# A change to a kernel

A Trainium2 kernel in Tile for eight cores. Each change is traced through the code before it is run; then its result is given, and at the end why.

## The inputs

From the reference program:

~~~python
D_MODEL = 1024
BATCH = 1
SEQ = 2048
DEPTH = 1
CHUNK = 64
CONV_WIDTH = 3
D_CONV = D_MODEL
HEAD_DIM = 64
N_HEADS = D_MODEL // HEAD_DIM
D_RWKV = N_HEADS * HEAD_DIM
DECAY_RANK = 64
AAA_RANK = 64
VMIX_RANK = 32
GATE_RANK = 128
N_EXPERTS = 32
N_GROUPS = 8
EXPERTS_PER_GROUP = N_EXPERTS // N_GROUPS
TOP_K = 2
D_EXPERT = 512
M_BLK = 128
NORM_EPS = 1e-6
LN_X_EPS = 64e-5
N_PLAIN = 3 * D_CONV + 2 * D_MODEL
N_SHIFT = 3 * D_RWKV + DECAY_RANK + AAA_RANK + GATE_RANK
N_IN = N_PLAIN + N_SHIFT
kernel_name = 'hybrid_conv_rwkv7_grouped_moe_trunk'
_drawn_inputs = setup_float32
def setup_float32(seed: int = 0) -> dict:
    key = jax.random.key(0)
    ks = jax.random.split(key, 32)
    f32 = jnp.float32
    nrm = lambda k, shape, scale: jax.random.normal(k, shape, f32) * scale
    inv = lambda n: float(n) ** -0.5
    return {
        'x': nrm(ks[0], (BATCH, SEQ, D_MODEL), 1.0),
        'c': nrm(ks[1], (BATCH, D_MODEL), 1.0),
        'w_ada': nrm(ks[2], (DEPTH, D_MODEL, 6 * D_MODEL), 0.5 * inv(D_MODEL)),
        'b_ada': nrm(ks[3], (DEPTH, 6 * D_MODEL), 0.01),
        'norm1_gain': 1.0 + nrm(ks[4], (DEPTH, D_MODEL), 0.05),
        'norm2_gain': 1.0 + nrm(ks[5], (DEPTH, D_MODEL), 0.05),
        'w_in': nrm(ks[6], (DEPTH, D_MODEL, N_IN), inv(D_MODEL)),
        'token_mu': jax.random.uniform(ks[7], (DEPTH, N_SHIFT), f32),
        'conv_w': nrm(ks[8], (DEPTH, CONV_WIDTH, D_CONV), inv(CONV_WIDTH)),
        'w0': jnp.linspace(-6.0, -1.0, D_RWKV, dtype=f32)[None, :] + nrm(ks[9], (DEPTH, D_RWKV), 0.1),
        'decay_up': nrm(ks[10], (DEPTH, DECAY_RANK, D_RWKV), 0.1 * inv(DECAY_RANK)),
        'a0': nrm(ks[11], (DEPTH, D_RWKV), 0.1),
        'aaa_up': nrm(ks[12], (DEPTH, AAA_RANK, D_RWKV), 0.5 * inv(AAA_RANK)),
        'gate_up': nrm(ks[13], (DEPTH, GATE_RANK, D_RWKV), inv(GATE_RANK)),
        'k_k': 0.85 + nrm(ks[14], (DEPTH, D_RWKV), 0.05),
        'k_a': 1.0 + nrm(ks[15], (DEPTH, D_RWKV), 0.05),
        'r_k': nrm(ks[16], (DEPTH, N_HEADS, HEAD_DIM), 0.1),
        'ln_x_w': 1.0 + nrm(ks[17], (DEPTH, D_RWKV), 0.05),
        'ln_x_b': nrm(ks[18], (DEPTH, D_RWKV), 0.01),
        'vmix_down': nrm(ks[19], (DEPTH - 1, D_MODEL, VMIX_RANK), inv(D_MODEL)),
        'vmix_up': nrm(ks[20], (DEPTH - 1, VMIX_RANK, D_RWKV), inv(VMIX_RANK)),
        'v0': nrm(ks[21], (DEPTH - 1, D_RWKV), 0.1),
        'w_out': nrm(ks[22], (DEPTH, D_MODEL, D_MODEL), inv(D_MODEL)),
        'w_router': nrm(ks[23], (D_MODEL, N_EXPERTS), inv(D_MODEL)),
        'router_bias': nrm(ks[24], (N_EXPERTS,), 0.01),
        'w_expert_in': nrm(ks[25], (DEPTH, N_EXPERTS, D_MODEL, 2 * D_EXPERT), inv(D_MODEL)),
        'w_expert_out': nrm(ks[26], (DEPTH, N_EXPERTS, D_EXPERT, D_MODEL), inv(D_EXPERT)),
        'final_gain': 1.0 + nrm(ks[27], (D_MODEL,), 0.05),
    }
def setup_float32(seed=0):
    import zlib
    import numpy as np
    out = dict(_drawn_inputs(seed))
    spreads = {}
    factors = {'decay_up': 8.0,
     'a0': 4.535,
     'k_k': 4.097,
     'k_a': 3.375,
     'ln_x_w': 3.959,
     'ln_x_b': 34.188}
    for name, (base, spread) in spreads.items():
        noise = np.random.default_rng([zlib.crc32(name.encode()), seed]).standard_normal(out[name].shape)
        drawn = base * np.exp(spread * noise) if base else spread * noise
        out[name] = __import__('jax').numpy.asarray(drawn.astype(out[name].dtype))
    for name, factor in factors.items():
        out[name] = (out[name] * factor).astype(out[name].dtype)
    return out
def setup_inputs():
    return {k: jnp.asarray(v).astype(jnp.bfloat16) for k, v in setup_float32(0).items()}
~~~

## The kernel

This version passes the check below. Parts that the changes do not touch are left out, as marked.

~~~python
import ml_dtypes
import numpy as np
import concourse.bass as bass
from concourse import mybir
from concourse.libnrt import PhysicalAddress, get_dma_mask_from_physical, logical_to_physical_core_id
F32 = mybir.dt.float32
BF = mybir.dt.bfloat16
I32 = mybir.dt.int32
U32 = mybir.dt.uint32
A = mybir.AluOpType
AF = mybir.ActivationFunctionType
AX = mybir.AxisListType
PS = bass.MemoryType.PSUM
DRAM = bass.MemoryType.DRAM
ALL = ("core_a", "core_b", "hbm")
S = 2048
D = 1024
LEVELS = (2, 4, 8, 16, 32, 64)
NT = 4
T = 128
NBS = 13
NB = 23
# ... lines 23 to 60 left out
DEBUG = None
def kernel(tc, ins, outs):
    nc = tc.nc
    V, SC, PE, G, SY = nc.vector, nc.scalar, nc.tensor, nc.gpsimd, nc.sync
    pid = nc.partition_id()
    out = outs[0]
    def act(o, i, f, bias=None, scale=None, accum=None):
        kw = {}
        if bias is not None:
            kw["bias"] = bias
        if scale is not None:
            kw["scale"] = scale
        if accum is not None:
            kw["accum_out"] = accum
        return SC.activation(o, i, f, **kw)
    def after(one, other):
        tc.add_manual_dep(one.ins, other.ins.name, mybir.DependencyInfo(mybir.DependencyClass.NoSync, mybir.DependencyReason.DATA),
                          reason="issue order")
    from contextlib import ExitStack
    es = ExitStack()
    with es:
        const = es.enter_context(tc.tile_pool(name="const", bufs=1))
        dram = es.enter_context(tc.tile_pool(name="dram", bufs=1, space=DRAM))
        carr, coff = _consts()
        NCON = carr.shape[1]
        ctab = nc.inline_tensor(carr)
        def C(k):
            o, n = coff[k]
            return cb[:, o:o + n]
        cc_ = const.tile([128, 8], BF, name="cc_")
        SY.dma_start(out=cc_[:], in_=ins["c"][0].rearrange("(k p) -> p k", p=128), allow_slow_non_contiguous=True)
        ada = const.tile([128, 48], F32, name="ada")
        scol = const.tile([128, 5, 8], BF, name="scol")
        s1 = const.tile([128, 8], F32, name="s1")
        merged = const.tile([128, 8, 4, 64], BF, name="merged")
        wp = es.enter_context(tc.tile_pool(name="wp", bufs=1))
        wei = wp.tile([128, 8, 4096], BF, name="wei")
# ... lines 98 to 102 left out
        def load_wei(g):
            for u in range(2):
                SY.dma_start(out=weiv[:, g, :, u * 256:(u + 1) * 256],
                             in_=wsi[bass.ds(pid % 4, 1), g, :, :, bass.ds((pid // 4) * 256 + u * 512, 256)].rearrange("e p k n -> (e p) k n"))
        h_es = ExitStack()
        hp = h_es.enter_context(tc.tile_pool(name="hp", bufs=1))
        win = wp.tile([128, 8, 8, 128], BF, name="win")
        wout = win[:].rearrange("p s k n -> p s (k n)")
        lall = hp.tile([128, 8, 2, 256], BF, name="lall")
        i_es = ExitStack()
        ip = i_es.enter_context(tc.tile_pool(name="init", bufs=1))
        ips = i_es.enter_context(tc.tile_pool(name="ips", bufs=2, space=PS))
        wlo = ip.tile([128, 8, 256], BF, name="wlo")
        wada = ip.tile([128, 8, 768], BF, name="wada")
        for kh in range(2):
            SY.dma_start(out=wada[:, kh * 4:kh * 4 + 4, :], in_=ins["w_ada"][0, kh * 512:(kh + 1) * 512, :].rearrange("(k p) n -> p k n", p=128))
        xown = const.tile([128, 2, D], BF, name="xown")
        for q in range(4):
            SY.dma_start(out=xown[(q % 2) * 64:(q % 2) * 64 + 64, q // 2, :], in_=ins["x"][0, bass.ds(pid * 64 + q * 512, 64), :])
        cb = const.tile([128, NCON], BF, name="cb")
        SY.dma_start(out=cb[:], in_=ctab[:, :])
        bada = ip.tile([128, 6], BF, name="bada")
        SY.dma_start(out=bada[:], in_=ins["b_ada"][0].rearrange("(j p) -> p j", p=128), allow_slow_non_contiguous=True)
        gn = const.tile([128, 2, 8], BF, name="gn")
        SY.dma_start(out=gn[:, 0, :], in_=ins["norm1_gain"][0].rearrange("(k p) -> p k", p=128), allow_slow_non_contiguous=True)
        pc = const.tile([128, 24], BF, name="pc")
        PCN = ["cw0", "cw1", "cw2", "w0", "a0", "kk", "ka", "rk", "lnw", "lnb", "mur", "muk", "muv", "mul1", "mul2"]
        def pcol(n, w=1):
            j = PCN.index(n)
            return pc[:, j:j + w]
# ... lines 133 to 135 left out
        for n, k in (("kk", "k_k"), ("w0", "w0"), ("a0", "a0"), ("ka", "k_a"), ("lnw", "ln_x_w"), ("lnb", "ln_x_b")):
            SY.dma_start(out=pcol(n), in_=ins[k][0, :].unsqueeze(1))
        wi = ins["w_in"][0].rearrange("(k p) n -> p k n", p=128)
        SY.dma_start(out=wlo[:], in_=wi[:, :, 8192:8448])
        def load_win(s):
            SY.dma_start(out=win[:, s], in_=wi[:, :, bass.ds(pid * 128 + s * 1024, 128)])
        for s in (6,):
            load_win(s)
        upd = const.tile([128, 128], BF, name="upd")
        upa = const.tile([128, 128], BF, name="upa")
        upg = const.tile([128, 128], BF, name="upg")
# ... lines 147 to 149 left out
        SY.dma_start(out=upa[64:128, :], in_=ins["aaa_up"][0])
        SY.dma_start(out=pcol("rk"), in_=ins["r_k"][0].flatten().unsqueeze(1))
        SY.dma_start(out=pcol("cw0", 3), in_=ins["conv_w"][0].rearrange("j p -> p j"), allow_slow_non_contiguous=True)
        SY.dma_start(out=upg[:], in_=ins["gate_up"][0])
        load_win(5)
        cf = ip.tile([128, 8], F32, name="cf")
        ct = ip.tile([128, 8], F32, name="ct")
        cond = ip.tile([128, 8], BF, name="cond")
# ... lines 158 to 160 left out
        pa = ips.tile([128, 512], F32, name="pa", tag="pi")
# ... lines 162 to 164 left out
        adal = const.tile([128, 6], F32, name="adal")
# ... lines 166 to 170 left out
        ss = ip.tile([128, 2], F32, name="ss")
        rst = ip.tile([128, 2], F32, name="rst")
        xs = ip.tile([128, 2, D], BF, name="xs")
        eps6 = const.tile([128, 1], F32, name="eps6")
        V.memset(eps6[:], 1e-6)
        for j in range(2):
            jk = ip.tile([128, D], BF, name="jk", tag="jk%d" % j)
# ... lines 178 to 184 left out
        for j in range(2):
            V.tensor_scalar(xs[:, j, :], xown[:, j, :], rst[:, j:j + 1], None, A.mult)
            pt = ips.tile([128, 8, 128], BF, name="pt", tag="pt")
# ... lines 188 to 196 left out
        lown = hp.tile([128, 2, 256], BF, name="lown")
        for m in range(2):
            pl_ = ips.tile([128, 256], F32, name="pl_", tag="pi")
# ... lines 200 to 216 left out
        pf = const.tile([128, 24], F32, name="pf")
        after(V.tensor_copy(pf[:, 0:15], pc[:, 0:15]), hlast)
        def P(n):
            j = PCN.index(n)
            return pf[:, j:j + 1]
        pd = const.tile([128, 12], F32, name="pd")
# ... lines 223 to 227 left out
        fgc = const.tile([128, 8], BF, name="fgc")
        SY.dma_start(out=fgc[:], in_=ins["final_gain"][:].rearrange("(k p) -> p k", p=128), allow_slow_non_contiguous=True)
        rbias_b = const.tile([128, 32], BF, name="rbias_b")
        SY.dma_start(out=rbias_b[:], in_=ins["router_bias"][:].unsqueeze(0).to_broadcast([128, 32]))
        rbias = const.tile([128, 32], F32, name="rbias")
        wr_b = const.tile([128, 8, 32], BF, name="wr_b")
        SY.dma_start(out=wr_b[:], in_=ins["w_router"][:, :].rearrange("(k p) e -> p k e", p=128))
        i_es.close()
        rowd = dram.tile([5, D], BF, name="rowd")
        zrow = const.tile([128, 512], BF, name="zrow")
        G.tensor_scalar(zrow[:], wei[:, 3, 0:512], 0.0, None, A.mult)
        ytok = dram.tile([S, D], BF, name="ytok")
        yv = ytok[:].rearrange("(a p) d -> p a d", p=128)
        for a_ in range(2):
            SY.dma_start(out=yv[:, :, a_ * 512:(a_ + 1) * 512], in_=zrow[:].unsqueeze(1).to_broadcast([128, 16, 512]))
        eoh = const.tile([128, 4], F32, name="eoh")
        etab = nc.inline_tensor(np.concatenate([np.eye(4), np.eye(4)], 0).astype(np.float32))
        SY.dma_start(out=eoh[:], in_=etab[bass.ds(pid, 1), :].to_broadcast([128, 4]))
        for g in range(4, 8):
            G.tensor_copy(wei[:, g, 0:4096:256], zrow[:, 0:16])
# ... lines 248 to 291 left out
            def split():
                for hh in range(2):
                    hs = slice(hh * 512, (hh + 1) * 512)
                    G.tensor_copy(xp[0][:, hs], x1h[hh])
                    G.tensor_tensor(xp[1][:, hs], x1h[hh], xp[0][:, hs], A.subtract)
            return logits, split
        lgr = const.tile([128, 2, 32], F32, name="lgr")
        st2 = const.tile([128, 2, 8], F32, name="st2")
# ... lines 300 to 306 left out
        hall = dram.tile([S, D], BF, name="hall")
        halls = [hall[j * 1024:(j + 1) * 1024, :] for j in range(2)]
        mview = merged[:].rearrange("p s (j q) t -> p j s (q t)", j=2)
        with tc.tile_pool(name="per", bufs=1) as per, tc.tile_pool(name="w2", bufs=2) as w2, tc.tile_pool(name="w3", bufs=3) as w3, \
                tc.tile_pool(name="w1", bufs=1) as w1, \
                tc.tile_pool(name="mm", bufs=2, space=PS) as mmp, tc.tile_pool(name="wk", bufs=3, space=PS) as wkp, tc.tile_pool(name="cvp", bufs=2, space=PS) as cvp, \
                tc.tile_pool(name="trp", bufs=1, space=PS) as trp:
            smask = per.tile([128, 512], F32, name="smask")
# ... lines 315 to 318 left out
            for q in range(2):
                e_ = per.tile([128, 4, 129], F32, name="eLb%d" % q)
                G.memset(e_[:, :, 0:1], 1.0)
                eLb.append(e_)
            NSB = 6
            Sbd = [per.tile([128, 128], BF, name="Sbd%d" % q) for q in range(NSB)]
            V.memset(Sbd[0][:], 0.0)
            cars = {n: per.tile([128, 1], BF, name="car_%s" % n) for n in ("r", "k", "v", "l1", "l2")}
            u = per.tile([128, 514], BF, name="ub")
            mixk = per.tile([128, S], BF, name="mixk")
            kka = per.tile([128, S], BF, name="kka")
            dcw = per.tile([128, 3, 128], BF, name="dcw")
            for j in range(3):
                V.tensor_scalar(dcw[:, j, :], C("ident"), P("cw%d" % j), None, A.mult)
            bdrk = per.tile([128, 128], BF, name="bdrk")
            V.tensor_scalar(bdrk[:], C("bd"), P("rk"), None, A.mult)
            eps5 = per.tile([128, 1], F32, name="eps5")
            V.memset(eps5[:], 64e-5)
            upgh = per.tile([128, 128], BF, name="upgh")
            V.tensor_scalar(upgh[:], upg[:], 0.5, None, A.mult)
            pgb = mmp.tile([128, 512], F32, name="pgb", tag="mm")
            PE.matmul(pgb[:, 0:1], upgh[:], C("one")[:, 0:1], start=True, stop=True)
            gbias = per.tile([128, 1], F32, name="gbias")
            V.tensor_copy(gbias[:], pgb[:, 0:1])
            kah = per.tile([128, 2], F32, name="kah")
            V.tensor_scalar(kah[:, 0:1], P("ka"), 0.5, None, A.mult)
            V.tensor_scalar(kah[:, 1:2], P("ka"), -0.5, 1.0, A.mult, A.add)
            def bt(pool, n, shape=(128, 512), dt=BF):
                return pool.tile(list(shape), dt, name=n, tag=n)
            def proj(i, lhs, pool=None):
                ps = (pool or mmp).tile([128, 512], F32, name="pj", tag="mm" if pool is None else "cv")
                for k in range(8):
                    PE.matmul(ps[:], lhs(k), hTv[:, i, k], start=(k == 0), stop=(k == 7))
                return ps
# ... lines 353 to 356 left out
            for q in range(2):
                b_ = per.tile([128, 2, 512], BF, name="Bz%d" % q)
                k_ = per.tile([128, 2, 512], BF, name="Kz%d" % q)
# ... lines 360 to 364 left out
            for lst, n in ((Vz, "Vz"), (Wz, "Wz"), (Uz, "Uz")):
                z = per.tile([128, 4, 3, 64], BF, name=n)
                G.memset(z[:, :, 1, :], 0.0)
                lst += [z, z]
            YI = {}
            for b in LEVELS:
                YI[b] = per.tile([128, 8, 128], BF, name="YI%d" % b)
                for hf in range(2):
                    G.tensor_copy(YI[b][:, hf * 4:hf * 4 + 4, :], C("ident").unsqueeze(1).to_broadcast([128, 4, 128]))
            def carry(t, i, w):
                if i:
                    G.tensor_copy(t[:, 0:w], t[:, 512:512 + w])
            def shifted(i, n, lhs, mi, omi, m):
                ps = proj(i, lhs)
                rw = bt(w2, "rw", (128, 513))
                G.tensor_copy(rw[:, 0:1], cars[n][:])
                act(rw[:, 1:513], ps[:], AF.Identity, scale=P(mi))
                G.tensor_copy(cars[n][:], rw[:, 512:513])
                V.scalar_tensor_tensor(m, ps[:], pd[:, 3 + omi:4 + omi], rw[:, 0:512], A.mult, A.add)
            def do_kk(i):
# ... lines 385 to 390 left out
                pz = mmp.tile([128, 512], F32, name="pz", tag="mm")
# ... lines 392 to 396 left out
            def shiftl(i, m, mi, omi, o):
                n = "l%d" % (m + 1)
                src = lall[:, :, m, i * 64:(i + 1) * 64]
                rw = bt(w1, "rwg", (128, 513)) if m else bt(w2, "rw", (128, 513))
                G.tensor_copy(rw[:, 0:1], cars[n][:])
                act(rw[:, 1:513].rearrange("p (r t) -> p r t", r=8), src, AF.Identity, scale=P(mi))
                G.tensor_copy(cars[n][:], rw[:, 512:513])
                V.scalar_tensor_tensor(o.rearrange("p (r t) -> p r t", r=8), src, pd[:, 3 + omi:4 + omi], rw[:, 0:512].rearrange("p (r t) -> p r t", r=8), A.mult, A.add)
            def seg(i, s):
                return proj(i, lambda k: win[:, s, k, :], cvp)
            sidx = [0]
            st_ = {}
            ycs = [per.tile([128, 512], BF, name="yc%d" % q) for q in range(2)]
            ggs = [per.tile([128, 512], BF, name="gg"), zrow]
            def do_prep(i):
# ... lines 412 to 423 left out
                pz = mmp.tile([128, 512], F32, name="pz", tag="mm")
# ... lines 425 to 427 left out
                EC = float(0.5 * np.exp(-0.5))
                V.tensor_scalar(lw[:], lw[:], -EC, -EC, A.mult, A.add)
                pz = mmp.tile([128, 512], F32, name="pz", tag="mm")
# ... lines 431 to 435 left out
                L = lw
# ... lines 437 to 444 left out
                def v3(t):
                    return t.rearrange("p (c t) -> p c t", c=4)
                QR = bt(w2, "QR", (128, 4, 2, 128))
# ... lines 448 to 451 left out
                GV = V if i == 0 else G
# ... lines 453 to 461 left out
                pz = mmp.tile([128, 512], F32, name="pz", tag="mm")
# ... lines 463 to 466 left out
            def load_wout(i, *segs):
                for g in segs if i == NT - 1 else ():
                    SY.dma_start(out=wout[:, g], in_=ins["w_out"][0, g * 128:(g + 1) * 128, :])
            def do_conv(i):
# ... lines 471 to 485 left out
                pcv = cvp.tile([128, 512], F32, name="pcv", tag="cv")
# ... lines 487 to 502 left out
                pz = cvp.tile([128, 512], F32, name="pz", tag="cv")
# ... lines 504 to 507 left out
            def do_wkv(i):
                ABT = bt(w2, "ABT", (128, 4, 2, 256))
                AKT = bt(w1, "AKT", (128, 4, 2, 256))
                Z = bt(w1, "Z", (128, 8, 128))
                ZT = bt(w1, "ZT", (128, 8, 128))
                TK = bt(w1, "TK", (128, 4, 4, 128))
                m2 = C("m2").unsqueeze(1).to_broadcast([128, 2, 256])
                idb2 = C("ident").unsqueeze(1).to_broadcast([128, 2, 128])
                q = i % 2
                mix, QR, eb = st_[i]['mix'], st_[i]['QR'], eLb[q]
                for c in range(4):
                    cs = slice(c * 128, (c + 1) * 128)
                    rhs = QR[:, c].rearrange("p a t -> p (a t)")
                    for src, dst in ((Bz[q], ABT), (Kz[q], AKT)):
                        pw = wkp.tile([128, 2, 256], F32, name="pw", tag="wk")
                        for h in range(2):
                            PE.matmul(pw[:, h, :], src[:, h, cs], rhs, start=True, stop=True)
                        if dst is AKT:
                            act(dst[:, c], pw[:], AF.Copy)
                        else:
                            V.tensor_tensor(dst[:, c], pw[:], m2, A.mult)
                            last = G.tensor_tensor(ABT[:, c, :, 0:128], ABT[:, c, :, 0:128], idb2, A.add)
                    pt = trp.tile([128, 4, 128], BF, name="ptr", tag="tr")
# ... lines 531 to 538 left out
                for c in range(4):
                    mk_ = G.tensor_tensor(AKT[:, c], AKT[:, c], m2, A.mult)
                    after(mk_, last)
                for hf in range(2):
                    sl = slice(hf * 4, hf * 4 + 4)
                    zi = V.tensor_tensor(ZT[:, sl, :], ABTv[:, sl, 0, :], C("lv1t").unsqueeze(1).to_broadcast([128, 4, 128]), A.mult)
                    pt = trp.tile([128, 4, 128], BF, name="ptz", tag="tr")
                    for u_ in range(4):
# ... lines 547 to 549 left out
                for b in LEVELS:
                    lm = C("lv%d" % b).unsqueeze(1).to_broadcast([128, 4, 64]).rearrange("p u (n b) -> p u n b", b=b)
                    half = lambda t, o: t.rearrange("p u (n a b) -> p u n a b", a=2, b=b)[:, :, :, o, :]
                    cmp3 = lambda t: t.rearrange("p u (n b) -> p u n b", b=b)
                    pys = []
                    for hf in range(2):
                        py = wkp.tile([128, 4, 64], F32, name="py", tag="wk")
# ... lines 557 to 562 left out
                    for hf in range(2):
                        sl = slice(hf * 4, hf * 4 + 4)
                        pz1 = wkp.tile([128, 2, 4, 64], F32, name="pz1", tag="wk")
# ... lines 566 to 577 left out
                px = wkp.tile([128, 4, 2, 64], F32, name="px", tag="wk")
# ... lines 579 to 582 left out
                for ch in range(2):
                    pu = wkp.tile([128, 2, 2, 2, 64], F32, name="pu", tag="wk")
# ... lines 585 to 592 left out
                pm = wkp.tile([128, 4, 128], F32, name="pm", tag="wk")
                for c in range(4):
                    PE.matmul(pm[:, c, :], C("ident"), C("ident"), start=True, stop=False)
                    for h in range(2):
                        PE.matmul(pm[:, c, :], pad(Wq, c, h), TK[:, c, 1, :], start=False, stop=(h == 1))
                V.tensor_tensor(Mt[:], pm[:], C("bd").unsqueeze(1).to_broadcast([128, 4, 128]), A.mult)
                pg = wkp.tile([128, 4, 128], F32, name="pg", tag="wk")
                for c in range(4):
# ... lines 601 to 606 left out
                for c in range(4):
# ... lines 608 to 610 left out
                    if not (i == NT - 1 and c == 3):
                        pst = wkp.tile([128, 128], F32, name="pst", tag="wk")
# ... lines 613 to 616 left out
                py = wkp.tile([128, 4, 128], F32, name="pyt", tag="wk")
# ... lines 618 to 624 left out
            def do_gn(i):
                Yt, bv, gg, yc = st_[i]["Yt"], st_[i]["bv"], st_[i]["gg"], st_[i]["yc"]
                gp, gt = (cvp, "cv") if i == NT - 1 else (mmp, "mm")
                pc_ = gp.tile([128, 512], F32, name="pz", tag=gt)
# ... lines 629 to 631 left out
                pv = gp.tile([128, 512], F32, name="pv", tag=gt)
# ... lines 633 to 636 left out
                if i == NT - 1:
# ... lines 638 to 643 left out
                    warm = cvp.tile([128, 512], F32, name="warmm", tag="cv")
# ... lines 645 to 651 left out
            def do_rows():
                after(V.tensor_copy(scol[:, 0, :], ada[:, 16:24]), st_[0]["last"])
                after(V.scalar_tensor_tensor(scol[:, 1, :], ada[:, 32:40], 1.0, gn[:, 1, :], A.add, A.mult), st_[0]["last"])
                after(V.tensor_copy(scol[:, 2, :], ada[:, 24:32]), st_[0]["last"])
                after(V.tensor_copy(scol[:, 3, :], ada[:, 40:48]), st_[0]["last"])
                after(V.tensor_copy(scol[:, 4, :], fgc[:]), st_[0]["last"])
                pr = trp.tile([40, 128], BF, name="pr", tag="tr")
                PE.transpose(pr[:], scol[:].rearrange("p a k -> p (a k)"), C("ident"))
                srow = per.tile([40, 128], BF, name="srow")
                act(srow[:], pr[:], AF.Copy)
                SY.dma_start(out=rowd[:].rearrange("a (k p) -> (a k) p", p=128), in_=srow[:])
            def wkv_hp(i):
                with tc.high_priority():
                    do_wkv(i)
            def conv(i):
                do_conv(i)
                if i == 0:
                    load_wei(i)
            do_kk(0)
            do_prep(0)
            do_kk(1)
            do_prep(1)
            wkv_hp(0)
            do_kk(2)
            do_prep(2)
            conv(0)
            conv(1)
            do_gn(0)
            wkv_hp(1)
            with tc.high_priority():
                do_gn(1)
            do_kk(3)
            do_prep(3)
            load_wout(3, 6, 5, 7)
            conv(2)
            do_rows()
            wkv_hp(2)
            with tc.collective(replica_groups=[list(range(8))], shared_outs=[mall0], sems=1) as cc:
                inc = cc.remote_dma_broadcast_einops(mall0, mview[:, 0], remote_sem=cc.sems[0], rearrange="R p S f -> S p R f")
                cc.wait_inc(cc.sems[0], inc, acquire=[mall0])
            conv(3)
            do_gn(2)
            SC.dma_start(out=r3.rearrange("p a d -> p (a d)"), in_=rowd[0:3].rearrange("a d -> (a d)").unsqueeze(0).to_broadcast([128, 3 * D]))
            xa = [bt(w1, "lw", dt=F32), bt(w1, "eM", dt=F32)]
            logits0, split0 = middle(0, mall0, [t[:] for t in xa], [smask[:], eLb[0][:].rearrange("p c t -> p (c t)")[:, 0:512]], r3, hrow0, hlo0, hT20, jk0, xp0,
                                     st2[:, 0], lgr[:, 0], lambda sh, dt: mmp.tile(sh, dt, name="pmid", tag="mm"))
            with tc.collective(replica_groups=[list(range(8))], shared_outs=[halls[0]], sems=1) as cc:
                inc = cc.remote_dma_broadcast_einops(halls[0].rearrange("(r p) f -> p r f", r=8), hrow0, remote_sem=cc.sems[0], repeat="R p f -> S p R f")
                cc.wait_inc(cc.sems[0], inc, acquire=[halls[0]])
            logits0()
            split0()
            wkv_hp(3)
            with tc.high_priority():
                do_gn(3)
        h_es.close()
        post = es.enter_context(tc.tile_pool(name="post", bufs=1))
        mall = post.tile([128, 8, 128], BF, name="mall")
        x1p = post.tile([128, 2, 2, D], BF, name="x1p")
        gsel = post.tile([128, 2, 9], F32, name="gsel")
        gall = post.tile([128, 8, 18], F32, name="gall")
        it8 = post.tile([128, 8], F32, name="it8")
        G.iota(it8[:], [[1, 8]], base=0, channel_multiplier=0, allow_small_or_imprecise_dtypes=True)
        rows = post.tile([128, 2, D], BF, name="rows")
        G.tensor_copy(rows[:, 0, 0:1], merged[:, 0, NT - 1, 0:1])
        SC.dma_start(out=rows[:].rearrange("p a d -> p (a d)"), in_=rowd[3:5].rearrange("a d -> (a d)").unsqueeze(0).to_broadcast([128, 2 * D]))
        mo_es = ExitStack()
        weo_es = ExitStack()
        wp2 = weo_es.enter_context(tc.tile_pool(name="wp2", bufs=1))
        weo = wp2.tile([128, 8, 2, D], BF, name="weo")
        mo = mo_es.enter_context(tc.tile_pool(name="mo", bufs=1))
        with tc.collective(replica_groups=[list(range(8))], shared_outs=[mall[:]], sems=1) as cc:
            (recv,) = cc.sems
            inc = cc.remote_dma_broadcast_einops(mall[:], mview[:, 1], remote_sem=recv, rearrange="R p S f -> S p R f")
            cc.wait_inc(recv, inc, acquire=[mall[:]])
        def load_weo(g):
            SY.dma_start(out=weo[:, g], in_=wso[bass.ds(pid % 4, 1), g, :, bass.ds((pid // 4) * 2, 2), :].rearrange("e p x d -> (e p) x d"))
        wsent = G.tensor_copy(weo[:, 0:4, 0, 0:1], mall[:, 0:4, 0:1])
        for g in range(4):
            load_weo(g)
        load_wei(1)
        with tc.tile_pool(name="rt", bufs=1) as rp, tc.tile_pool(name="rps", bufs=2, space=PS) as rps, \
                tc.collective(replica_groups=[list(range(8))], shared_outs=[gall[:], halls[1]], sems=2) as cc:
            rg, rh = cc.sems
            x1 = rp.tile([128, D], F32, name="x1")
            h2 = rp.tile([128, D], F32, name="h2")
            hrow = rp.tile([128, D], BF, name="hrow")
            hlo = rp.tile([128, D], BF, name="hlo")
            h2T = rp.tile([128, 2, 8, 128], BF, name="h2T")
            jk = rp.tile([128, D], BF, name="jk2")
            lg = rp.tile([128, 2, 32], F32, name="lg")
            hv = lambda t: [t[:, hh * 512:(hh + 1) * 512] for hh in range(2)]
            logits1, split1 = middle(1, mall[:], hv(x1), hv(h2), r3, hrow[:], hlo[:], h2T[:], jk[:], [x1p[:, l, 1, :] for l in range(2)],
                                     st2[:, 1], lg[:, 1], lambda sh, dt: rps.tile(sh, dt, name="pmx%d" % len(sh), tag="pmx"))
            ih = cc.remote_dma_broadcast_einops(halls[1].rearrange("(r p) f -> p r f", r=8), hrow[:], remote_sem=rh, repeat="R p f -> S p R f")
            tsig = rp.tile([128, 1], F32, name="tsig")
            after(act(lg[:, 0], lgr[:, 0], AF.Sigmoid), act(tsig[:], st2[:, 1, 3:4], AF.Sigmoid))
            logits1()
            after(G.tensor_copy(rbias[:], rbias_b[:]), wsent)
            sel = rp.tile([128, 2, 8, 4], F32, name="sel")
            lg4 = lg[:].rearrange("p j (g e) -> p j g e", e=4)
            V.tensor_tensor(sel[:].rearrange("p j g e -> p j (g e)"), lg[:], rbias[:].unsqueeze(1).to_broadcast([128, 2, 32]), A.add)
            tt = [rp.tile([128, 2, 8], F32, name="tt%d" % k) for k in range(10)]
            V.tensor_tensor(tt[0][:], sel[:, :, :, 0], sel[:, :, :, 1], A.max)
            V.tensor_tensor(tt[1][:], sel[:, :, :, 0], sel[:, :, :, 1], A.min)
            V.tensor_tensor(tt[2][:], sel[:, :, :, 2], sel[:, :, :, 3], A.max)
            V.tensor_tensor(tt[3][:], sel[:, :, :, 2], sel[:, :, :, 3], A.min)
            V.tensor_tensor(tt[4][:], tt[0][:], tt[2][:], A.max)
            V.tensor_tensor(tt[5][:], tt[0][:], tt[2][:], A.min)
            V.tensor_tensor(tt[6][:], tt[1][:], tt[3][:], A.max)
            V.tensor_tensor(tt[7][:], tt[5][:], tt[6][:], A.max)
            V.tensor_tensor(tt[8][:], tt[4][:], tt[7][:], A.add)
            gmx = rp.tile([128, 2], F32, name="gmx")
            V.tensor_reduce(gmx[:], tt[8][:], AX.X, A.max)
            V.tensor_tensor(tt[9][:], tt[8][:], gmx[:].unsqueeze(2).to_broadcast([128, 2, 8]), A.is_equal)
            V.tensor_scalar(tt[9][:], tt[9][:], -100.0, 100.0, A.mult, A.add)
            V.tensor_tensor(tt[9][:], tt[9][:], it8[:].unsqueeze(1).to_broadcast([128, 2, 8]), A.add)
            V.tensor_reduce(gsel[:, :, 0], tt[9][:], AX.X, A.min)
            oh = rp.tile([128, 2, 8], F32, name="oh")
            V.tensor_tensor(oh[:], it8[:].unsqueeze(1).to_broadcast([128, 2, 8]), gsel[:, :, 0:1].to_broadcast([128, 2, 8]), A.is_equal)
            wm = rp.tile([128, 2, 8, 4], F32, name="wm")
            V.tensor_tensor(wm[:], sel[:], tt[7][:].unsqueeze(3).to_broadcast([128, 2, 8, 4]), A.is_ge)
            V.tensor_tensor(wm[:], wm[:], oh[:].unsqueeze(3).to_broadcast([128, 2, 8, 4]), A.mult)
            for j in range(2):
                V.tensor_reduce(gsel[:, j, 1:5], wm[:, j].rearrange("p g e -> p e g"), AX.X, A.add)
            V.tensor_tensor(wm[:], wm[:], lg4, A.mult)
            for j in range(2):
                V.tensor_reduce(gsel[:, j, 5:9], wm[:, j].rearrange("p g e -> p e g"), AX.X, A.add)
            i1 = cc.remote_dma_broadcast_einops(gall[:], gsel[:].rearrange("p j f -> p (j f)"), remote_sem=rg, repeat="R p f -> S p R f")
            cc.wait_inc(rg, i1, acquire=[gall[:]])
            cc.wait_inc(rh, ih, acquire=[halls[1]])
            for l in range(2):
                after(G.tensor_copy(x1p[:, l, 0, :], xp0[l]), wsent)
            split1()
            G.tensor_copy(weo[:, 4:5, 0, 0:1], gall[:, 4:5, 0:1])
            for g in range(2, 4):
                G.tensor_copy(wei[:, g, 0:4096:256], gall[:, 0, 0:16])
                load_wei(g)
            load_weo(4)
            s16 = post.tile([128, 4, 128], BF, name="s16")
            s16n = (np.arange(128)[None, None, :] == 64 + 16 * np.arange(4)[None, :, None] + (np.arange(128) % 16)[:, None, None])
            s16d = nc.inline_tensor(s16n.astype(np.float32).astype(ml_dtypes.bfloat16))
        mo_es.close()
        with tc.tile_pool(name="so", bufs=1) as so, tc.tile_pool(name="mw", bufs=3) as mw, tc.tile_pool(name="mg", bufs=6) as mg:
            sidx_ = so.tile([128, NB], I32, name="sidx_")
            gidx = so.tile([128, NB], I32, name="gidx")
            wslot = so.tile([128, NB], F32, name="wslot")
            bgi = so.tile([128, NB + 1], I32, name="bgi")
            with tc.tile_pool(name="sps", bufs=1, space=PS) as sps:
                gf = gall[:].rearrange("p r (j f) -> p (r j) f", f=9)
                sm = so.tile([128, 8, 16], F32, name="sm")
                V.memset(sm[:], 1.0)
                V.memset(sm[:, :, 0:1], 0.0)
                one8 = so.tile([128, 8], F32, name="one8")
                V.memset(one8[:], 1.0)
                itb = so.tile([128, NB + 1], F32, name="itb")
                G.iota(itb[:], [[1, NB + 1]], base=0, channel_multiplier=0, allow_small_or_imprecise_dtypes=True)
                bth = so.tile([128, NB], F32, name="bth")
                G.iota(bth[:], [[128, NB]], base=128, channel_multiplier=0, allow_small_or_imprecise_dtypes=True)
                its = so.tile([128, 128], BF, name="its")
                G.iota(its[:], [[1, 128]], base=0, channel_multiplier=0, allow_small_or_imprecise_dtypes=True)
                tval = so.tile([128, 1], F32, name="tval")
                G.iota(tval[:], [[1, 1]], base=0, channel_multiplier=1, allow_small_or_imprecise_dtypes=True)
                itt = so.tile([128, 16], F32, name="itt")
                G.iota(itt[:].rearrange("p (r j) -> p r j", j=2), [[128, 8], [1024, 2]], base=-S, channel_multiplier=0, allow_small_or_imprecise_dtypes=True)
                oh = so.tile([128, 8, 16], F32, name="oh2")
                V.tensor_tensor(oh[:], it8[:].unsqueeze(2).to_broadcast([128, 8, 16]), gf[:, :, 0].unsqueeze(1).to_broadcast([128, 8, 16]), A.is_equal)
                ohb = so.tile([128, 8, 16], BF, name="ohb")
                iohb = V.tensor_tensor(ohb[:], oh[:], gf[:, :, bass.ds(pid % 4 + 1, 1)].rearrange("p a o -> p o a").to_broadcast([128, 8, 16]), A.mult)
                pw = sps.tile([128, 8, 16], F32, name="pws")
                pt = sps.tile([128, 8, 16], F32, name="pts")
                ohf = ohb[:].rearrange("p a b -> p (a b)")
                PE.matmul(pt[:].rearrange("p a b -> p (a b)"), C("one"), ohf, start=True, stop=True)
                PE.matmul(pw[:].rearrange("p a b -> p (a b)"), C("usm"), ohf, start=True, stop=True)
                warm = sps.tile([128, 512], F32, name="warm")
                for t in range(14):
                    PE.matmul(warm[:], ohf, rows[:, 1, 0:512], start=(t == 0), stop=(t == 13))
                wv = so.tile([128, 16], F32, name="wv")
                after(V.tensor_reduce(wv[:], gf[:, :, 5:9], AX.X, A.add), iohb)
                V.reciprocal(wv[:], wv[:])
                V.tensor_tensor(wv[:], wv[:], gf[:, :, bass.ds(pid % 4 + 5, 1)].rearrange("p a o -> p (a o)"), A.mult)
                inc_ = so.tile([128, 8, 16], F32, name="inc_")
                iscan = V.tensor_tensor_scan(inc_[:].rearrange("p a b -> p (a b)"), sm[:].rearrange("p a b -> p (a b)"), pt[:].rearrange("p a b -> p (a b)"), 0.0, A.mult, A.add)
                wvh = so.tile([128, 2, 16], BF, name="wvh")
                G.tensor_copy(wvh[:, 0, :], wv[:])
                G.tensor_tensor(wvh[:, 1, :], wv[:], wvh[:, 0, :], A.subtract)
                nbi = so.tile([128, 2, 8], I32, name="nbi")
                V.tensor_scalar(nbi[:, 0], inc_[:, :, 15], 127.0, None, A.add)
                V.tensor_scalar(nbi[:, 1], nbi[:, 0], 7, None, A.arith_shift_right)
                nbg = so.tile([128, 8], F32, name="nbg")
                V.tensor_copy(nbg[:], nbi[:, 1])
                bend = so.tile([128, 8], F32, name="bend")
                V.tensor_tensor_scan(bend[:], one8[:], nbg[:], 0.0, A.mult, A.add)
                stg = so.tile([128, 8], F32, name="stg")
                V.tensor_tensor(stg[:], bend[:], nbg[:], A.subtract)
                V.tensor_scalar(stg[:], stg[:], 128.0, 128.0, A.mult, A.add)
                V.tensor_tensor(inc_[:], inc_[:], pw[:], A.add)
                V.tensor_tensor(inc_[:], inc_[:], stg[:].unsqueeze(2).to_broadcast([128, 8, 16]), A.add)
                pos = so.tile([128, 8, 16], F32, name="pos")
                V.tensor_tensor(pos[:], inc_[:], ohb[:], A.mult)
                posf = so.tile([128, 16], I32, name="posf")
                with nc.allow_low_precision("whole numbers"):
                    V.tensor_reduce(posf[:], pos[:].rearrange("p a b -> p b a"), AX.X, A.add)
                posi = so.tile([128, 16], I32, name="posi")
                V.tensor_scalar(posi[:], posf[:], 127, None, A.bitwise_and)
                blk = so.tile([128, 16], F32, name="blk")
                V.tensor_tensor(blk[:], posf[:], posi[:], A.subtract)
                sp = so.tile([128, 16], BF, name="sp")
                V.tensor_copy(sp[:], posi[:])
                bs0 = so.tile([128, 16, NB], BF, name="bs0")
                ibs = V.tensor_tensor(bs0[:], blk[:].unsqueeze(2).to_broadcast([128, 16, NB]), bth[:].unsqueeze(1).to_broadcast([128, 16, NB]), A.is_equal)
                bsel = so.tile([128, 16, 4, NB], BF, name="bsel")
                SC.mul(bsel[:, :, 1, :], bs0[:], tval[:])
                G.tensor_tensor(bsel[:, :, 0, :], bs0[:], itt[:].unsqueeze(2).to_broadcast([128, 16, NB]), A.mult)
                for l in range(2):
                    G.tensor_tensor(bsel[:, :, 2 + l, :], bs0[:], wvh[:, l, :].unsqueeze(2).to_broadcast([128, 16, NB]), A.mult)
                ssel = so.tile([128, 16, 128], BF, name="ssel")
                prev = ibs
                for t in range(0, 16, 4):
                    now = V.tensor_tensor(ssel[:, t:t + 4, :], its[:].unsqueeze(1).to_broadcast([128, 4, 128]), sp[:, t:t + 4].unsqueeze(2).to_broadcast([128, 4, 128]), A.is_equal)
                    after(now, prev)
                    prev = now
                pidx = sps.tile([128, 2, NB], F32, name="pidx")
                pwsl = sps.tile([128, 2, NB], F32, name="pwsl")
                for pp, c in ((pidx, 0), (pwsl, 2)):
                    for t in range(16):
                        ipx = PE.matmul(pp[:].rearrange("p a b -> p (a b)"), ssel[:, t, :], bsel[:, t, c:c + 2].rearrange("p a b -> p (a b)"), start=(t == 0), stop=(t == 15))
                for t in range(20):
                    w_ = PE.matmul(warm[:], ssel[:, 15, :], rows[:, 1, 0:512], start=(t == 0), stop=(t == 20 - 1))
                    after(w_, ipx)
                sig = so.tile([128, 1], F32, name="sig")
                act(sig[:], wv[:, 0:1], AF.Silu)
                sif = so.tile([128, 2, NB], F32, name="sif")
                V.tensor_scalar(sif[:, 0, :], pidx[:, 0, :], float(S), None, A.add)
                V.tensor_tensor(sif[:, 1, :], pidx[:, 1, :], sif[:, 0, :], A.add)
                ig_ = V.tensor_scalar(gidx[:], sif[:, 1, :], float(S - 1), None, A.min)
                V.tensor_copy(sidx_[:], sif[:, 1, :])
                V.tensor_copy(sif[:, 0, :], pwsl[:, 0, :])
                V.tensor_tensor(wslot[:], sif[:, 0, :], pwsl[:, 1, :], A.add)
                cb2 = so.tile([128, NB, 8], F32, name="cb2")
                after(V.tensor_tensor(cb2[:], itb[:, 0:NB].unsqueeze(2).to_broadcast([128, NB, 8]), bend[:].unsqueeze(1).to_broadcast([128, NB, 8]), A.is_ge), ig_)
                bgf = so.tile([128, NB + 1], F32, name="bgf")
                V.tensor_reduce(bgf[:, 0:NB], cb2[:], AX.X, A.add)
                V.tensor_scalar(bgf[:, 0:NB], bgf[:, 0:NB], 7.0, None, A.min)
                after(V.tensor_copy(bgf[:, NB:NB + 1], bend[:, 7:8]), ig_)
                V.tensor_copy(bgi[:], bgf[:])
            with tc.tile_pool(name="tps", bufs=2, space=PS) as tps, tc.tile_pool(name="gps", bufs=2, space=PS) as gps, \
                    tc.tile_pool(name="aps", bufs=1, space=PS) as aps, tc.tile_pool(name="yps", bufs=3, space=PS) as yps:
                live = {}
                def gather(b):
                    gv = PE.value_load(bgi[0:1, b:b + 1], min_val=0, max_val=7)
                    xg = mg.tile([128, D], BF, name="xg", tag="xg")
                    ig = G.indirect_dma_start(out=xg[:], out_offset=None, in_=hall[:],
                                              in_offset=bass.IndirectOffsetOnAxis(ap=gidx[:, b:b + 1].bitcast(U32), axis=0))
                    if b == 1:
                        after(G.tensor_copy(weo[:, 5:8, 0, 0:1], gidx[:, 0:3].unsqueeze(2)), ig)
                        for g in range(5, 8):
                            load_weo(g)
                        G.tensor_copy(s16[:, 0, 0:1], gidx[:, 0:1])
                        SY.dma_start(out=s16[:], in_=s16d[:, :, :])
                    live[b] = [gv, xg]
                def turn(b):
                    xg = live[b][1]
                    pt = tps.tile([128, 8, 128], BF, name="ptx", tag="ptx")
                    for k in range(8):
                        PE.transpose(pt[:, k, :], xg[:, k * 128:(k + 1) * 128], C("ident"))
                    xgT = mw.tile([128, 8, 128], BF, name="xgT", tag="xgT")
                    SC.copy(xgT[:, 0:4], pt[:, 0:4])
                    SC.copy(xgT[:, 4:8], pt[:, 4:8])
                    live[b][1] = xgT
                def gateup(b, between=None):
                    gv, xgT = live[b]
                    pg = gps.tile([128, 512], F32, name="pge", tag="pge")
                    for k in range(8):
                        if between and k in between:
                            between[k]()
                        PE.matmul(pg[:], xgT[:, k, :], weiv[:, bass.ds(gv, 1), k, :].rearrange("p a n -> p (a n)"), start=(k == 0), stop=(k == 7))
                    sgt = mw.tile([128, 256], BF, name="sgt", tag="sgt")
                    act(sgt[:], pg[:, 0:256], AF.Silu)
                    ac = mw.tile([128, 256], BF, name="ac", tag="ac")
                    V.tensor_tensor(ac[:], pg[:, 256:512], sgt[:], A.mult)
                    live[b][1] = ac
                def turn2(b):
                    ac = live[b][1]
                    pa = aps.tile([128, 2, 128], BF, name="pac", tag="pac")
                    for x in range(2):
                        PE.transpose(pa[:, x, :], ac[:, x * 128:(x + 1) * 128], C("ident"))
                    acT = mw.tile([128, 2, 128], BF, name="acT", tag="acT")
                    V.tensor_copy(acT[:], pa[:])
                    live[b][1] = acT
                def down(b):
                    gv, acT = live.pop(b)
                    ysb = mw.tile([128, D], BF, name="ysb", tag="ysb")
                    py = [yps.tile([128, 512], F32, name="pye", tag="pye") for hh in range(2)]
                    for hh in range(2):
                        for x in range(2):
                            PE.matmul(py[hh][:], acT[:, x, :], weo[:, bass.ds(gv, 1), x, hh * 512:(hh + 1) * 512].rearrange("p a d -> p (a d)"),
                                      start=(x == 0), stop=(x == 1))
                    for hh in range(2):
                        V.scalar_tensor_tensor(ysb[:, hh * 512:(hh + 1) * 512], py[hh][:], wslot[:, b:b + 1], rows[:, 0, hh * 512:(hh + 1) * 512], A.mult, A.mult)
                    G.indirect_dma_start(out=ytok[:], out_offset=bass.IndirectOffsetOnAxis(ap=sidx_[:, b:b + 1].bitcast(U32), axis=0),
                                         in_=ysb[:], in_offset=None, bounds_check=S - 1, oob_is_err=False)
                def blocks(lo, hi):
# ... lines 954 to 959 left out
                    for b in range(lo, hi):
# ... lines 961 to 969 left out
                        if b + ahead < hi:
                            gather(b + ahead)
                nbv = nc.values_load(bgi[0:1, NB:NB + 1], min_val=0, max_val=NB)
                with tc.manual_schedule(engines={mybir.EngineType.PE}):
                    blocks(0, NBS)
                    warm = gps.tile([128, 512], F32, name="warmg", tag="pge")
                    for t in range(8):
                        PE.matmul(warm[:], C("ident"), rows[:, 1, 0:512], start=(t == 0), stop=(t == 7))
                edges = (NBS, NBS + 1, NBS + 3, NBS + 6, NB)
                def rest(e):
                    if e == len(edges) - 1:
                        return
                    with tc.If(nbv > edges[e]):
                        blocks(edges[e], edges[e + 1])
                        rest(e + 1)
                rest(0)
        weo_es.close()
        with tc.tile_pool(name="fin", bufs=1) as fp, tc.tile_pool(name="fps", bufs=1, space=PS) as fps:
            ylq = [fp.tile([128, 4, D], BF, name="yl%d" % q) for q in range(4)]
            jk = fp.tile([128, D], BF, name="jk3")
            st = fp.tile([128, 2, 4], F32, name="st3")
            ob = fp.tile([128, 2, D], BF, name="ob")
            oall = [fp.tile([128, 8, D], BF, name="oall%d" % j) for j in range(2)]
            ov = out[0].rearrange("(j h r t) d -> j h t r d", j=2, h=2, r=8)
            oq = [oall[q // 2][(q % 2) * 64:(q % 2) * 64 + 64] for q in range(4)]
            pys = [[fps.tile([128, 512], F32, name="pyf%d_%d" % (q, hh)) for hh in range(2)] for q in range(4)]
            ET = mybir.EngineType
# ... lines 997 to 1005 left out
                        def spread(q):
                            return cc.remote_dma_broadcast_einops(ylq[q][:], ytok[(q // 2) * 1024:(q // 2 + 1) * 1024, :].rearrange("(s h b t) d -> h s t b d", s=8, h=2, t=16)[q % 2],
                                                                  remote_sem=sy[q], rearrange="R S t b d -> S (R t) b d")
                        def start(q):
                            for hh in range(2):
                                for l in range(2):
                                    PE.matmul(pys[q][hh][0:q % 2 * 64 + 64, :], C("ident")[:, 0:q % 2 * 64 + 64], x1p[:, l, q // 2, hh * 512:(hh + 1) * 512], start=(l == 0), stop=False)
# ... lines 1013 to 1045 left out
~~~

## The check

Each version is built for the chip and then run in the instruction-level simulator with its race detector on. The run must end, and the outputs must be finite and agree with the reference within bounds. A version can fail by a data race, a semaphore race, a deadlock, NaN or inf, wrong values, a read of memory that it has not written, or a refusal by the build. The simulator fills memory that was never written with NaN and refuses most reads of bytes that still belong to an earlier tile. Tile gives a tile its slot at its first write; tiles of one tag take their slots in the order in which the code first writes them, while other ready work may be reordered; a deadlock over slots is found when the kernel is built.

## Change 1, to the kernel above

~~~diff
--- before.py
+++ after.py
@@ -856,25 +856,27 @@
                 blk = so.tile([128, 16], F32, name="blk")
                 V.tensor_tensor(blk[:], posf[:], posi[:], A.subtract)
                 sp = so.tile([128, 16], BF, name="sp")
-                V.tensor_copy(sp[:], posi[:])
+                prev = V.tensor_copy(sp[:], posi[:])
                 bs0 = so.tile([128, 16, NB], BF, name="bs0")
-                ibs = V.tensor_tensor(bs0[:], blk[:].unsqueeze(2).to_broadcast([128, 16, NB]), bth[:].unsqueeze(1).to_broadcast([128, 16, NB]), A.is_equal)
+                G.tensor_tensor(bs0[:], blk[:].unsqueeze(2).to_broadcast([128, 16, NB]), bth[:].unsqueeze(1).to_broadcast([128, 16, NB]), A.is_equal)
                 bsel = so.tile([128, 16, 4, NB], BF, name="bsel")
                 SC.mul(bsel[:, :, 1, :], bs0[:], tval[:])
                 G.tensor_tensor(bsel[:, :, 0, :], bs0[:], itt[:].unsqueeze(2).to_broadcast([128, 16, NB]), A.mult)
                 for l in range(2):
                     G.tensor_tensor(bsel[:, :, 2 + l, :], bs0[:], wvh[:, l, :].unsqueeze(2).to_broadcast([128, 16, NB]), A.mult)
                 ssel = so.tile([128, 16, 128], BF, name="ssel")
-                prev = ibs
                 for t in range(0, 16, 4):
                     now = V.tensor_tensor(ssel[:, t:t + 4, :], its[:].unsqueeze(1).to_broadcast([128, 4, 128]), sp[:, t:t + 4].unsqueeze(2).to_broadcast([128, 4, 128]), A.is_equal)
                     after(now, prev)
                     prev = now
                 pidx = sps.tile([128, 2, NB], F32, name="pidx")
                 pwsl = sps.tile([128, 2, NB], F32, name="pwsl")
+                ipx = None
                 for pp, c in ((pidx, 0), (pwsl, 2)):
                     for t in range(16):
-                        ipx = PE.matmul(pp[:].rearrange("p a b -> p (a b)"), ssel[:, t, :], bsel[:, t, c:c + 2].rearrange("p a b -> p (a b)"), start=(t == 0), stop=(t == 15))
+                        was, ipx = ipx, PE.matmul(pp[:].rearrange("p a b -> p (a b)"), ssel[:, t, :], bsel[:, t, c:c + 2].rearrange("p a b -> p (a b)"), start=(t == 0), stop=(t == 15))
+                        if was is not None:
+                            after(ipx, was)
                 for t in range(20):
                     w_ = PE.matmul(warm[:], ssel[:, 15, :], rows[:, 1, 0:512], start=(t == 0), stop=(t == 20 - 1))
                     after(w_, ipx)
~~~

### Trace

1. Hunk contents, in diff order.
 - `prev = V.tensor_copy(sp[:], posi[:])` only binds the instruction to a name. It reads posi I32 and writes sp BF [128,16].
 - `bs0` moves from V to G. The operands stay blk F32 [128,16,NB] broadcast, bth F32 broadcast, and output BF [128,16,23].
 - `prev = ibs` goes, so the first ssel compare is ordered after the sp copy instead of the bs0 compare.
 - `ipx = None`, then a chain of `after(ipx, was)` links 32 matmuls into pidx and pwsl (PSUM pool sps). No tile, tag, shape or semaphore is added.

2. Names. Is `ibs` still read anywhere? Its one printed reader, `prev = ibs`, is removed in the same hunk, and `prev` has a value before `after(now, prev)` at t=0. The left-out part of `blocks` holds block scheduling and cannot be checked, but nothing printed there refers to `ibs`.

3. Is the new G instruction legal? The Trainium skill's PSUM page forbids GpSimd any PSUM operand. `blk = so.tile(...)`, `bth = so.tile(...)` and `bs0 = so.tile(...)` come from pool so, which has no `space=PS`, so all three are in SBUF. Mixed dtypes appear on G already: `G.tensor_tensor(wvh[:, 1, :], wv[:], wvh[:, 0, :], A.subtract)` reads F32 and BF and writes BF, and the bsel multiplies use broadcasts. What is new is `A.is_equal` on G. The Trainium skill lists elementwise tensor_tensor for this engine and names no exclusion of compares; this remains a small residual doubt, not a printed fault.

4. Values. blk is posf minus its low 7 bits, a whole multiple of 128. bth is 128, 256, ..., 128·23 = 2944. For t=0 with, say, posf = 128+5, posi = 5, blk = 128, and column 0 matches. A middle position 1408+17 gives blk 1408, column 10. An unselected token has posf 0, blk 0, and matches no column. Both are exact in fp32, and 0/1 is exact in BF, so changing engine leaves bs0 bit-identical.

5. Who orders the bs0 accesses? Writers of its inputs: V for blk, `G.iota(bth[:], ...)` for bth. Readers: `SC.mul(bsel[:, :, 1, :], bs0[:], tval[:])` and three G multiplies. All are tile accesses, so Tile derives V→G, G→SC and G→G waits. The GpSimd warning about a Q7 core reading partitions another core wrote does not bite: bs0, bth and the multiplies all start at partition 0 and stay on the same partition. Tile also tracks the read-after-write.

6. V neighbours. Before, bs0 stood between the sp copy and ssel. Now the compare at t=0 may directly follow the sp copy and reads `sp[:, 0:4]`. The Vector page warns that the per-op drain does not make such a read safe. Could the `NoSync` edge stand in for the data wait? The sp copy and ssel share tile sp, so Tile records the RAW from access history; the manual edge is an added ordering edge. Nothing printed says that it replaces one. At t=4, 8, 12 the same sp copy is earlier still, and the ssel slices `t:t+4` are disjoint.

7. PE chain by hand. At pp=pidx, t=0: the right side evaluates the old `ipx`, None, then issues the matmul; was=None, no edge. At t=1: was is matmul 0. At pwsl t=0: was is pidx t=15. At pwsl t=15: was is t=14, and ipx ends as the last pwsl matmul, the one the 20 `warm` matmuls follow, as before. Each edge points from later code to earlier code on the same engine.

8. Can the chain close a cycle? pidx needs bsel planes 0, 1 (G, SC); pwsl needs planes 2, 3 (G). None of those writers needs pidx or pwsl. bs0 needs blk from V, whose ancestors are pt, pw and the scans, never a later G result except wvh, which needs only wv. No tile here waits for a slot released by a later matmul.

9. Accumulation. pidx and pwsl are separate PSUM tiles in pool sps, which never share a bank while live, so `start=(t == 0)` of pwsl clears no bits of pidx. MATMULs finish in program order, and V reads pidx after its own dependency.

10. Weighing. Every access keeps a tracked producer, and the order edges all point backwards. The riskiest new access is the first ssel compare reading sp right behind its copy. It is closed by both using tile `sp`, with the edge only added. Residual doubts are the compare opcode on G and how a NoSync edge merges with a data edge. The forecast is a pass.

Verdict before the run: it passes the check (chance of passing: 86 in 100).

### Result

The version was refused by the build.

~~~text
AssertionError: tensor_tensor on nc.gpsimd: is_equal with in0 dt.float32, in1 dt.float32 and out dt.bfloat16 has no Pool-engine datapath: with a floating-point out the Pool engine runs only pow, or add, subtract and mult on floating-point inputs (neuron-cc: NCC_IBIR766 "the Pool engine only supports pow/add/subtract/mult for float TensorTensor", or NCC_IXCG966 / NCC_IXCG083 when in0 is a 32- or 64-bit integer); use nc.vector.tensor_tensor
~~~

## Trying a fix

The message refuses a `tensor_tensor` on `nc.gpsimd` with `is_equal`, both inputs float32 and a bfloat16 output. Among the printed Pool instructions only the moved `G.tensor_tensor(bs0[:], ... A.is_equal)` fits: `blk` and `bth` are F32 tiles and `bs0` is BF. For a `tensor_tensor` with a floating-point output the Pool engine runs only pow, or add, subtract and mult on floating-point inputs, so the change of engine in that line set the refusal off; step 3 raised the opcode as a doubt and let it pass. The other printed Pool `tensor_tensor` lines use mult, add or subtract. A repair can supply the same 0/1 mask on an engine whose `tensor_tensor` has the compare. Vector ran this exact instruction before the change, so only that line returns to it, while the new order of `ssel` and the matmul chain stay.

~~~diff
--- before.py
+++ after.py
@@ -859,5 +859,5 @@
                 prev = V.tensor_copy(sp[:], posi[:])
                 bs0 = so.tile([128, 16, NB], BF, name="bs0")
-                G.tensor_tensor(bs0[:], blk[:].unsqueeze(2).to_broadcast([128, 16, NB]), bth[:].unsqueeze(1).to_broadcast([128, 16, NB]), A.is_equal)
+                V.tensor_tensor(bs0[:], blk[:].unsqueeze(2).to_broadcast([128, 16, NB]), bth[:].unsqueeze(1).to_broadcast([128, 16, NB]), A.is_equal)
                 bsel = so.tile([128, 16, 4, NB], BF, name="bsel")
                 SC.mul(bsel[:, :, 1, :], bs0[:], tval[:])
~~~

The compare runs again on the engine that accepted it, with the same operands and values. Tile derives the waits of the `bsel` writers on `bs0`. The compare now has no manual edge to `ssel`, so Vector may run either first; both need only earlier results and neither reads the other, so no cycle arises. No tile or space is added. The matmul chain points backwards throughout. What remains is a fault that the build refusal hid, which looks unlikely. Chance of passing: 93 in 100.

The patched version passed the check.

The run confirms that the build accepts the compare on Vector and that the check passes; the patched version was not run on a chip. The patch cures the fault for the check. It gives up the change's move of the `bs0` compare to GpSimd, so that compare shares Vector's queue with `ssel` again, but without the old order edge. The `ssel` order and the matmul chain stay.

## Why change 1 failed

The rule comes from the build's refusal: for a floating-point output GpSimd has only a short list of `tensor_tensor` operations, and the compare is not on it. No order of events enters; opcode, dtypes and engine decide. Before the change the choice of V protected the compare, and the G instructions around it, `A.mult` into `bsel` and `A.subtract` into `wvh`, are on the list.

On a chip. The build refuses this version, so no program exists and nothing reaches a chip.

The trace in hindsight. Step 3 went wrong. It singled out the new element, "What is new is `A.is_equal` on G", and then ranked it as no more than "a small residual doubt". It reasoned from G arithmetic with mixed dtypes to a compare, although dtype was not the open point; the operation was.

The printed code gave a hint. The float-output `G.tensor_tensor` calls printed use add, subtract or mult, while the printed `is_equal`, `is_ge`, `max` and `min` tensor_tensor calls are all on V. That pattern does not prove a rule, but it made the opcode the place for the risk. Step 10 instead ranked the `sp` read first.

Step 4's claim that the engine change leaves `bs0` bit-identical presumes an instruction that G cannot be given. Step 8 wrongly counts `wvh` among the ancestors of `blk`: apart from the `A.subtract` that fills `wvh` itself, only the `bsel` multiplies read `wvh`, so its finding of no cycle is not touched. The patched version keeps the `ssel` order and the matmul chain and passes, which agrees with the conclusions of steps 6 to 9 that these orders break nothing.

To carry over. When a tensor_tensor is put on GpSimd, check the operation itself against what that engine runs for the output dtype, besides memory space and dtypes: with a floating-point output its tensor_tensor runs only pow, or add, subtract and mult on floating-point inputs, and a tensor_tensor with any other operation, such as `is_equal`, is refused by the build.
